# A change to a kernel

A Trainium2 kernel in Tile. Each change is traced through the code before it is run; then its result is given, and at the end why.

## The inputs

From the reference program:

~~~python
D_MODEL = 2048
BATCH = 1
SEQ = 256
DEPTH = 1
N_META = 16
CONV_W = D_MODEL // 2
N_CONV_GROUPS = 16
CONV_K = 3
RWKV_W = D_MODEL // 2
HEAD_N = 64
N_RWKV_HEADS = RWKV_W // HEAD_N
DECAY_LORA = 96
AAA_LORA = 96
GATE_LORA = 256
D_FF = 5632
FFN_K = 3
RMS_EPS = 1e-6
GN_EPS = 64e-5
DECAY_SCALE = math.exp(-0.5)
CONV_COLS = 3 * CONV_W
RWKV_COLS = 3 * RWKV_W + DECAY_LORA + AAA_LORA + GATE_LORA
IN_COLS = CONV_COLS + RWKV_COLS
N_MIXERS = 4
HEAD_DIM = 64
N_HEADS = D_MODEL // HEAD_DIM
N_KV_HEADS = N_HEADS // 4
GQA_GROUP = N_HEADS // N_KV_HEADS
WINDOW = 128
Q_BLOCK = 128
DIFF_HEADS = D_MODEL // (2 * HEAD_DIM)
DIFF_V_DIM = 2 * HEAD_DIM
HGRN_HEAD_DIM = 128
HGRN_HEADS = D_MODEL // HGRN_HEAD_DIM
HGRN_CHUNK = 64
IDX_HEADS = 16
IDX_DIM = 64
TOPK_MAX = 256
CONV_WIDTH = 3
NUM_BUCKETS = 32
MAX_DISTANCE = 128
N_SWA = len(range(0, DEPTH, N_MIXERS))
N_DIFF = len(range(1, DEPTH, N_MIXERS))
N_HGRN = len(range(2, DEPTH, N_MIXERS))
SWA_IN = sum(SWA_SPLITS)
def setup_inputs(seed=0):
    out = dict(first_inputs(seed))
    for name, value in second_inputs(seed + 1).items():
        if name != "x":
            out[name + "_2"] = value
    return out
def setup_inputs(seed=0):
    import zlib
    import numpy as np
    out = dict(_drawn_inputs(seed))
    spreads = {}
    factors = {'w_decay_up': 8.0, 'k_k': 7.489, 'ln_x_b': 3.223, 'swa_sinks_2': 5.346}
    for name, (base, spread) in spreads.items():
        noise = np.random.default_rng([zlib.crc32(name.encode()), seed]).standard_normal(out[name].shape)
        drawn = base * np.exp(spread * noise) if base else spread * noise
        out[name] = __import__('jax').numpy.asarray(drawn.astype(out[name].dtype))
    for name, factor in factors.items():
        out[name] = (out[name] * factor).astype(out[name].dtype)
    return out
~~~

## The kernel

This version passes the check below. Parts that the changes do not touch are left out, as marked.

~~~python
import math
from contextlib import ExitStack
import numpy as np
import concourse.bass as bass
import concourse.tile as tile
from concourse import mybir
from concourse._compat import with_exitstack
F32 = mybir.dt.float32
F32R = mybir.dt.float32r
AF = mybir.ActivationFunctionType
ALU = mybir.AluOpType
AX = mybir.AxisListType
PSUM = bass.MemoryType.PSUM
DRAM = bass.MemoryType.DRAM
P = 128
D = 2048
KB = D // P
SEQ = 256
META = 16
T = SEQ + META
T0 = 14
NT = T - T0
TC = T - 12
DFF = 5632
FB = DFF // P
CW = 1024
RW = 1024
RMS_EPS = 1e-6
GN_EPS = 64e-5
DECAY = math.exp(-0.5)
CH = 64
NCK = 5
NH = 32
LN_SHIFT = 16
PARTS = [(0, 12), (12, 12), (24, 12), (36, 8)]
UK = 2
TABLE_TANH = "exp_and_others"
TABLE_LN = "natural_log_exp_and_others"
TABLE_SILU = "silu_and_others"
class Meter:
    def __init__(self, eng, fixed, per):
        self._eng, self._fixed, self._per = eng, fixed, per
        self.spent = 0.0
    def __getattr__(self, name):
        f = getattr(self._eng, name)
        def call(o, *args, **kw):
            n = 1
            for s in o.shape[1:]:
                n *= s
            per = self._per * (6.0 if name == "reciprocal" else 1.0)
            if name != "dma_start":
                self.spent += self._fixed + per * n
            return f(o, *args, **kw)
        return call
class Weights:
    def __init__(self, nc, act, dve, pools, plan, nraw, nring, dk):
# ... lines 57 to 61 left out
        for w, col, ncols, k0, nk in plan:
            self.starts.append(len(self.units))
            for d in range(0, nk, dk):
                n = min(dk, nk - d)
                self.loads.append((w, col, ncols, k0 + d, n))
                for k in range(0, n, UK):
                    self.units.append((len(self.loads) - 1, k, k0 + d + k, min(UK, n - k), ncols))
        self.starts.append(len(self.units))
        self.raw, self.hi, self.lo = {}, {}, {}
        self.n_load = 0
        self.n_split = 0
    def load_to(self, j):
        while self.n_load < min(len(self.loads), j):
            w, col, ncols, k0, nk = self.loads[self.n_load]
            t = self.raw_pool.tile([P, nk * ncols], F32, tag="raw", name="raw")
            v = t.rearrange("p (k c) -> p k c", c=ncols)
            self.nc.sync.dma_start(v, w[k0 * P:(k0 + nk) * P, col:col + ncols].rearrange("(k p) c -> p k c", p=P))
            self.raw[self.n_load] = t
            self.n_load += 1
    def ensure(self, u):
        last = min(u, len(self.units) - 1)
        while self.n_split <= last:
# ... lines 84 to 87 left out
            hi = self.hi_pool.tile([P, nk * ncols], F32R, tag="hi", name="hi")
            lo = self.lo_pool.tile([P, nk * ncols], F32R, tag="lo", name="lo")
# ... lines 90 to 96 left out
def kernel_body(ctx, tc, a, out, dbg=None):
# ... lines 98 to 101 left out
    def dump(name, ap):
        if name in dbg:
            nc.sync.dma_start(dbg[name], ap)
    V = Meter(nc.vector, 0.07, 1.04e-3)
    A = Meter(nc.scalar, 0.10, 0.84e-3)
    G = Meter(nc.gpsimd, 0.19, 2.0e-3)
    PEM = Meter(nc.tensor, 0.01, 1.67e-3)
# ... lines 109 to 114 left out
    s_in = a["swa_w_in_2"][0]
    s_out = a["swa_w_out_2"][0]
    f_up = a["ffn_w_up_2"][0]
    f_dn = a["ffn_w_down_2"][0]
    stop = dbg.get("stop", 99)
    RC = 3 * CW
    def plan_cols(w, cols, k0=0, nk=KB, ncols=256):
        return [(w, c, ncols, k0, nk) for c in cols]
    order = [("R", 0), ("R", 1), ("C", 0), ("C", 1), ("R", 2), ("R", 3), ("C", 2), ("C", 3)]
    plan1 = [(w_in, RC + 3072, 192, 0, KB), (w_in, RC + 3264, 256, 0, KB)]
    for kind, jj in order:
        if kind == "R":
            plan1 += plan_cols(w_in, [RC + s * RW + jj * 256 for s in (1, 0, 2)])
        else:
            plan1 += plan_cols(w_in, [s * CW + jj * 256 for s in (1, 2, 0)])
    for half in range(2):
        plan1 += plan_cols(w_out, range(0, D, 256), half * 8, 8)
    def plan_ffn(wu, wd):
        pl = []
        for pi, (b0, nb) in enumerate(PARTS):
            for c in range(nb // 2):
                pl += plan_cols(wu, [b0 * P + c * 256, DFF + b0 * P + c * 256])
                if pi > 0 and c == 0:
                    pl += plan_cols(wd, range(0, D, 256), *PARTS[pi - 1])
        b0, nb = PARTS[-1]
        pl += plan_cols(wd, (0, 256), b0, nb - 2)
        pl += plan_cols(wd, (0, 256), b0 + nb - 2, 2)
        pl += plan_cols(wd, range(512, D, 256), b0, nb)
        return pl
    plan2 = plan_ffn(w_gu, w_dn)
    plan2 += plan_cols(s_in, (2048, 2304, 2560, 2816)) + plan_cols(s_in, range(0, D, 256))
    plan2 += plan_cols(s_out, (0, 256), 0, 14) + plan_cols(s_out, (0, 256), 14, 2)
    plan2 += plan_cols(s_out, range(512, D, 256))
    plan2 += plan_ffn(f_up, f_dn)
    right = ExitStack()
    def pool(stack, name, bufs, side=None, **kw):
        return stack.enter_context(tc.tile_pool(name=name, bufs=bufs, side=side, reuse_waits="tile", **kw))
    w1s = ExitStack()
    w1p = [pool(w1s, n, b, side="right") for n, b in (("raw1", 3), ("hi1", 6), ("lo1", 6))]
    mixs = ExitStack()
    mixp = pool(mixs, "mixp", 1, side="right")
    cst = pool(ctx, "cst", 1)
    xs = pool(ctx, "xs", 1)
    hpool = pool(ctx, "hpool", 1)
    dram = ctx.enter_context(tc.tile_pool(name="dscr", bufs=1, space=DRAM))
    acc_ps = ctx.enter_context(tc.tile_pool(name="accps", bufs=4, space=PSUM))
    bg_ps = ctx.enter_context(tc.tile_pool(name="bgps", bufs=4, space=PSUM))
    cur = {"W": Weights(nc, A, V, w1p, plan1, 3, 6, 4), "e": 0, "table": None}
    bg = []
    credit = [0.0, 0.0]
    def step(g):
        try:
            next(g)
        except StopIteration:
            bg.remove(g)
    def step_bg(unit_time):
        pe0 = PEM.spent
        credit[0] = min(2.0, credit[0] + unit_time)
        credit[1] = min(2.0, credit[1] + unit_time)
        for g in list(bg):
# ... lines 175 to 182 left out
            credit[1] -= A.spent - a0 - dp
    held = set()
    def hold(name):
        while name in held:
            yield
        held.add(name)
    def drain(*gs):
        while any(g in bg for g in gs):
            for g in list(bg) if held else gs:
                if g in bg:
                    step(g)
    def bps(name="bg"):
        return bg_ps.tile([P, 512], F32, tag="bg", name=name)
    evicts = []
    def evict(g):
        bg.insert(0, g)
        evicts.append(g)
    def gemm(widths, rhs_h, rhs_l, N, ps=None, start=True, stop=True, stagger=False):
        W, e = cur["W"], cur["e"]
        cur["e"] += 1
        u0, u1 = W.starts[e], W.starts[e + 1]
        k0 = W.units[u0][2]
        kl = W.units[u1 - 1][2] + W.units[u1 - 1][3] - 1
        if ps is None:
            while len(evicts) > 1:
                drain(evicts.pop(0))
            ps = [acc_ps.tile([P, 512], F32, tag="acc", name="acc") for _ in widths]
        cbs = []
        c0 = 0
        for m, pt in zip(widths, ps):
            cbs.append((c0, m, pt))
            c0 += m
        def run(u, some):
            _, _, uk0, unk, _ = W.units[u]
            for k in range(unk):
                kb = uk0 + k
                st = start and kb == k0
                sp = stop and kb == kl
                for c0, m, pt in some:
                    o = pt[:m, :N]
                    hi, lo = W.hi[u][:, k, c0:c0 + m], W.lo[u][:, k, c0:c0 + m]
                    nc.tensor.matmul(o, hi, rhs_h(kb), start=st, stop=False)
                    nc.tensor.matmul(o, hi, rhs_l(kb), start=False, stop=False)
                    nc.tensor.matmul(o, lo, rhs_h(kb), start=False, stop=sp)
            v0, a0 = V.spent, A.spent
            W.ensure(u + W.ahead + 1)
            t = unk * 3 * (N / 2400.0 + 0.0025) * len(some)
            credit[0] -= V.spent - v0
            credit[1] -= A.spent - a0
            step_bg(t)
        if stagger:
            W.ensure(u1 - 1)
            for cb in cbs:
                for u in range(u0, u1):
                    run(u, [cb])
        else:
            for u in range(u0, u1):
                W.ensure(u)
                run(u, cbs)
        for u in range(u0, u1):
            del W.hi[u], W.lo[u]
        return ps
    def need(name):
        if cur["table"] != name:
            nc.scalar.preload_act_table_set(name)
            cur["table"] = name
    def tanh(o, i, **kw):
        need(TABLE_TANH)
        A.activation(o, i, AF.Tanh, **kw)
    def ln_exp(o, i, scale, bias=None):
        need(TABLE_LN)
        A.activation(o, i, AF.Ln, scale=scale)
        if bias is None:
            A.activation(o, o, AF.Exp, scale=-0.5)
        else:
            A.activation(o, o, AF.Exp, scale=-0.5, bias=bias)
    def newton(y, x, half, t):
        A.activation(t, y, AF.Square)
        V.scalar_tensor_tensor(t, x, -half, t, op0=ALU.mult, op1=ALU.mult)
        V.scalar_tensor_tensor(y, t, 1.5, y, op0=ALU.add, op1=ALU.mult)
    def rsqrt_mean(r, ps, t):
        ln_exp(r, ps, 1.0 / D)
        newton(r, ps, 0.5 / D, t)
    def split_x(hi, lo, src):
        A.activation(hi, src, AF.Copy)
        V.tensor_tensor(lo, src, hi.bitcast(F32), op=ALU.subtract)
    ph0s = ExitStack()
    ph0 = pool(ph0s, "ph0", 1)
    cc = cst.tile([P, 384], F32, name="cc")
# ... lines 272 to 275 left out
    xt = [ph0.tile([P, D], F32, name=f"xt{g}") for g in range(2)]
    mt = ph0.tile([META, D], F32, name="mt")
    gr = ph0.tile([KB, P], F32, name="gr")
# ... lines 279 to 285 left out
    ones = cst.tile([P, P], F32, name="ones")
    V.memset(ones, 1.0)
    cvals = cst.tile([P, 4], F32, name="cvals")
# ... lines 289 to 291 left out
    pcol = cst.tile([P, 640], F32, name="pcol")
# ... lines 293 to 295 left out
    def param(name, src, nrows, width=P):
        pidx[name] = n_rows[0]
        off = 0
        while off < nrows:
            t, r = divmod(n_rows[0], P)
            n = min(P - r, nrows - off)
            row_loads.append((t, r, n, width, src, off))
            off += n
            n_rows[0] += n
# ... lines 305 to 319 left out
    def pc(name, i=0, rows=P):
        j = pidx[name] + i
        return pcol[:rows, j:j + 1]
    prow = [ph0.tile([P, P], F32, name=f"prow{t}") for t in range(ptiles)]
    for t in range(ptiles):
# ... lines 325 to 328 left out
    gcol = cst.tile([P, KB], F32, name="gcol")
# ... lines 330 to 332 left out
    xh = xs.tile([P, KB, T], F32R, tag="xh", name="xh")
    xl = xs.tile([P, KB, T], F32R, tag="xl", name="xl")
    h_dram = dram.tile([P, KB, T], F32, name="h_dram")
    hst = ph0.tile([P, KB, T], F32, name="hst")
    def load_x(k):
        pt = bps()
        transpose(pt[:, 0:META], mt[:, k * P:(k + 1) * P], ident[:META, :META])
        for g in range(2):
            transpose(pt[:, META + g * P:META + (g + 1) * P], xt[g][:, k * P:(k + 1) * P], ident)
        gk = gcol[:, k:k + 1]
        A.activation(xh[:, k, :], pt[:, :T], AF.Copy, scale=gk)
        V.scalar_tensor_tensor(xl[:, k, :], pt[:, :T], gk, xh[:, k, :].bitcast(F32), op0=ALU.mult, op1=ALU.subtract)
        if k % 2:
            V.tensor_copy(hst[:, k, :], pt[:, :T])
        else:
            A.activation(hst[:, k, :], pt[:, :T], AF.Copy)
    tb = ph0.tile([33, NH], F32, name="tb")
    ohm = ph0.tile([33, 384], F32, name="ohm")
# ... lines 351 to 353 left out
    dB = dram.tile([NH, 384], F32, name="dB")
# ... lines 355 to 359 left out
    rsb = hpool.tile([P, T], F32, tag="rs", name="rs_in")
    mu1 = cst.tile([P, 28], F32, name="mu1")
    wa_h = cst.tile([P, 16], F32, name="wa_h")
    ka_h = cst.tile([P, 16], F32, name="ka_h")
    def first_gen():
# ... lines 365 to 369 left out
        sst = ph0.tile([P, 3], F32, name="sst")
        junk = ph0.tile([P, D], F32, name="junk")
# ... lines 372 to 375 left out
        for i, (n, off) in enumerate(((META, 0), (P, META), (P, META + P))):
            dg = ph0.tile([P, P], F32, name=f"dg{i}")
# ... lines 378 to 394 left out
        ext = ph0.tile([32, 384], F32, name="ext")
        V.tensor_copy(ext, pe[0:32, 0:384])
        nc.gpsimd.dma_start(dB, ext)
    def mul(name, i=0, rows=P):
        j = pidx[name] + i
        return pcol[:rows, j:j + 1], mu1[:rows, j - pidx["mu_wd"]:j - pidx["mu_wd"] + 1]
    xa = lambda k: xh[:, k, :]
    xb = lambda k: xl[:, k, :]
    xac = lambda k: xh[:, k, 12:T]
    xbc = lambda k: xl[:, k, 12:T]
    fg = first_gen()
    bg.append(fg)
    credit[0] = credit[1] = 1e9
    pz = gemm([96, 96], xa, xb, T)
    drain(fg)
    credit[0] = credit[1] = 0.0
    ph0s.close()
    mixc = mixp.tile([P, 8, NT], F32, tag="m0", name="mixc")
    mixr = mixp.tile([P, 8, NT], F32, tag="m1", name="mixr")
# ... lines 414 to 417 left out
    zs = [rp1.tile([P, T + 1], F32, name=f"z{i}") for i in range(4)]
    for z in zs:
        V.memset(z[:, 0:1], 0.0)
    WL = 17 + 4 * 65
    escan = rp1.tile([P, WL], F32, name="escan")
    wst = [rp1.tile([P, WL], F32, name=f"wst{i}") for i in range(2)]
# ... lines 424 to 427 left out
    ARs = [rp1.tile([P, 2, NCK, 2, CH], F32, name=f"AR{i}") for i in range(2)]
    BKs = [rp1.tile([P, 2, NCK, 2, CH], F32, name=f"BK{i}") for i in range(2)]
    Vs = [rp1.tile([P, 2, NCK * CH], F32, name=f"V{i}") for i in range(2)]
# ... lines 431 to 434 left out
    rs2 = rp1.tile([P, TC], F32, name="rs2c")
    V.tensor_tensor(rs2, rsb[:, 12:], rsb[:, 12:], op=ALU.mult)
    wdt = rp1.tile([96, T], F32, name="wdt")
    adt = rp1.tile([96, T], F32, name="adt")
    sgt = rp1.tile([P, 2, T], F32, name="sgt")
    def meta_main(t):
        return t[:, 0:META], t[:, META:T].rearrange("p (c s) -> p c s", s=CH)
    def slots(t, prev):
        o = 0 if prev else 1
        return t[:, o:o + META], t[:, 17:].rearrange("p (c s) -> p c s", s=65)[:, :, o:o + CH]
    def shift(z, mu, mu_1, dst, rows=P):
        t1 = tmp.tile([P, T], F32, tag="t1", name="t1")
        A.activation(t1[:rows], z[:rows, 1:T + 1], AF.Copy, scale=mu_1)
        V.scalar_tensor_tensor(dst, z[:rows, 0:T], mu, t1[:rows], op0=ALU.mult, op1=ALU.add)
    def wa_gen(pz):
        for i in range(2):
            V.tensor_tensor(zs[i][:96, 1:], pz[i][:96, :T], rsb[:96], op=ALU.mult)
        yield
        m, m1 = mul("mu_wd", 0, 96)
        shift(zs[0], m, m1, wdt, 96)
        tanh(wdt, wdt)
        yield
        m, m1 = mul("mu_ad", 0, 96)
        shift(zs[1], m, m1, adt, 96)
        yield
    def gd_gen(pz):
        for i in range(2):
            V.tensor_tensor(zs[2 + i][:, 1:], pz[i][:, :T], rsb, op=ALU.mult)
        yield
        for i in range(2):
            m, m1 = mul("mu_gd", i)
            t2 = tmp.tile([P, T], F32, tag="k", name="t2")
            shift(zs[2 + i], m, m1, t2)
            tanh(t2, t2, scale=0.5)
            V.tensor_scalar(sgt[:, i, :], t2, 0.5, 0.5, op0=ALU.mult, op1=ALU.add)
            yield
    def co(h):
        return (h % 2) * P + (h // 2) * 64
    def rwkv(jj, ev):
        sl = jj % 2
        AR, BK, Vt = ARs[sl], BKs[sl], Vs[sl]
        wdu = rp2.tile([96, 256], F32, name="wdu")
        aau = rp2.tile([96, 256], F32, name="aau")
        gup = rp2.tile([P, 2, 256], F32, name="gup")
# ... lines 479 to 482 left out
        PC = rp2.tile([P, 2, NCK], F32, name="PC")
        bv = rp2.tile([P, 2, NT], F32, name="bv")
        Pm = [tmp.tile([P, WL], F32, tag="Pm", name="Pm") for _ in range(2)]
# ... lines 486 to 488 left out
        for p in range(2):
# ... lines 490 to 494 left out
            th[p] = tmp.tile([P, T], F32, tag="tw", name="th")
            ta[p] = tmp.tile([P, T], F32, tag="ta", name="ta")
# ... lines 497 to 500 left out
        for p in range(2):
            rec = tmp.tile([P, T], F32, tag="sq", name="rec")
            up = tmp.tile([P, T], F32, tag="t1", name="up")
            dn = tmp.tile([P, T], F32, tag="k", name="dn")
# ... lines 505 to 511 left out
            Pi[p] = tmp.tile([P, WL], F32, tag="Pi", name="Pi")
# ... lines 513 to 529 left out
        for p in range(2):
            j = 2 * jj + p
            kt = tmp.tile([P, T], F32, tag="k", name="kt")
# ... lines 533 to 535 left out
            sq = tmp.tile([P, T], F32, tag="sq", name="sq")
# ... lines 537 to 540 left out
            ssk = tmp.tile([P, T], F32, tag="sq", name="ssk")
            rn = tmp.tile([P, T], F32, tag="rn", name="rn")
            rt2 = tmp.tile([P, T], F32, tag="rt2", name="rt2", bufs=1)
            V.tensor_scalar(ssk, pn[:, :T], 1e-24, None, op0=ALU.max)
            ln_exp(rn, ssk, float(2.0 ** LN_SHIFT), c_ln)
            fac = tmp.tile([P, T], F32, tag="t1", name="fac")
            V.tensor_scalar(fac, ta[p], ka_h[:, j:j + 1], ka_h[:, 8 + j:9 + j], op0=ALU.mult, op1=ALU.add)
            k2[p] = tmp.tile([P, T], F32, tag="k2", name="k2")
# ... lines 549 to 552 left out
            kkn = tmp.tile([P, T], F32, tag="tw", name="kkn")
            V.scalar_tensor_tensor(kkn, kt, pc("k_k", j), rn, op0=ALU.mult, op1=ALU.mult)
            av = tmp.tile([P, T], F32, tag="t1", name="av")
            A.activation(av, ta[p], AF.Copy, scale=0.5, bias=0.5)
            b = tmp.tile([P, T], F32, tag="sq", name="b")
# ... lines 558 to 574 left out
        for p in range(2):
            j = 2 * jj + p
            rt = tmp.tile([P, T], F32, tag="k", name="rt")
# ... lines 578 to 583 left out
            rk = tmp.tile([P, T], F32, tag="sq", name="rk")
# ... lines 585 to 589 left out
            yield
        held.remove("tmp")
        ev["r_done"] = True
        def vgen():
            for p in range(2):
                while "tmp" in held:
                    yield
                j = 2 * jj + p
                m, m1 = mul("mu", 16 + j)
                shift(ev["v"][p], m, m1, Vt[:, p, 48:])
                V.tensor_tensor(bv[:, p, :], bv[:, p, :], Vt[:, p, 48 + T0:], op=ALU.mult)
                yield
        ev["vgen"] = vgen
        AS = rp2.tile([P, NCK, 4, P], F32, name="AS")
        for cs in ((0, 1), (2, 3), (4,)):
            pg = [bps(), bps()]
            for ci, c in enumerate(cs):
                for p in range(2):
                    for hh in range(2):
                        q = (2 * ci + p) * P
                        mm(pg[hh][:, q:q + P], BK[64 * hh:64 * hh + 64, p, c].rearrange("p s t -> p (s t)"),
                           AR[64 * hh:64 * hh + 64, p, c].rearrange("p s t -> p (s t)"), start=True, stop=True)
            nn = len(cs)
            for hh in range(2):
                V.tensor_tensor(AS[:, cs[0]:cs[0] + nn, 2 * hh:2 * hh + 2, :],
                                pg[hh][:, :2 * nn * P].rearrange("p (c h s) -> p c h s", s=P, h=2),
                                gmask[:, None, None, :].to_broadcast([P, nn, 2, P]), op=ALU.mult)
                yield
        yield from hold("inv")
        dA = dram.tile([36, 32, 32], F32, tag="dA", name="dA", bufs=2)
        dX = dram.tile([36, 32, 32], F32, tag="dX", name="dX", bufs=2)
# ... lines 621 to 624 left out
        AU = rp1.tile([36, 32, 32], F32, tag="AU", name="AU")
        X = rp1.tile([36, 32, 32], F32, tag="X", name="X")
# ... lines 627 to 631 left out
        for i in range(31):
            n, m = i + 1, 31 - i
            px = rp1.tile([36, 272], F32, tag="px", name="px")
# ... lines 635 to 644 left out
        TG = rp1.tile([64, 512], F32, name="TG")
# ... lines 646 to 659 left out
        A.activation(AS[0:32, 1:5, :, 32:64].rearrange("i c h t -> i (c h) t"),
                     p21[0:32].rearrange("i (u t) -> i u t", t=32), AF.Copy)
        held.remove("inv")
        yield
        S = None
        Yt = rp2.tile([P, 2, NT], F32, name="Yt")
        def tok(c):
            pt = bps()
            for p in range(2):
                transpose(pt[:, p * P:(p + 1) * P], BK[:, p, c].rearrange("p s t -> p (s t)"), ident)
                mm(pt[64:128, 256 + p * P:256 + (p + 1) * P], Vt[:, p, c * CH:(c + 1) * CH], ident,
                   start=True, stop=True)
            bt = rp2.tile([P, 256], F32, name="bt")
            uv = rp2.tile([P, 256], F32, name="uv")
            A.activation(bt, pt[:, 0:256], AF.Copy)
            A.activation(uv[64:128], pt[64:128, 256:512], AF.Copy)
            V.memset(uv[0:64], 0.0)
            return bt, uv
        nxt = tok(0)
        yield
        for c in range(NCK):
# ... lines 681 to 691 left out
            ws = rp2.tile([64, 2, 128], F32, name="ws")
# ... lines 693 to 704 left out
            if c + 1 < NCK:
# ... lines 706 to 709 left out
                Sn = rp2.tile([P, 2, 64], F32, name="S")
                pv = pS[:, 0:128].rearrange("p (a v) -> p a v", v=64)
                dec = PC[:, :, c:c + 1].to_broadcast([P, 2, 64])
                if S is None:
                    V.tensor_tensor(Sn, pv, dec, op=ALU.mult)
                else:
                    V.tensor_tensor(Sn, pv, S, op=ALU.add)
                    V.tensor_tensor(Sn, Sn, dec, op=ALU.mult)
            tt = 62 if c == 0 else 0
            n = CH - tt
            pY = bps()
# ... lines 721 to 725 left out
            for h in range(4):
                p, hh = h % 2, h // 2
                mm(pY[64 * hh:64 * hh + 64, p * 64:p * 64 + n], uv[:, co(h):co(h) + 64],
                   AS[:, c, h, 64 + tt:128], start=S is None, stop=S is None or p == 1)
            yo = 0 if c == 0 else 2 + (c - 1) * CH
            A.activation(Yt[:, :, yo:yo + n], pY[:, 0:128].rearrange("p (a t) -> p a t", t=64)[:, :, 0:n], AF.Copy)
            if c + 1 < NCK:
                S = Sn
            yield
        yield from hold("tmp")
        for p in range(2):
            j = 2 * jj + p
            pm = bps()
            mm(pm[:, :NT], bones, Yt[:, p, :], start=True, stop=True)
            yc = tmp.tile([P, NT], F32, tag="k", name="yc")
            V.scalar_tensor_tensor(yc, pm[:, :NT], -1.0 / 64, Yt[:, p, :], op0=ALU.mult, op1=ALU.add)
            sq = tmp.tile([P, NT], F32, tag="sq", name="sq2")
# ... lines 743 to 746 left out
            xe = tmp.tile([P, NT], F32, tag="sq", name="xe")
            rs = tmp.tile([P, NT], F32, tag="rn", name="rs2")
            rt2 = tmp.tile([P, NT], F32, tag="rt2", name="rt3", bufs=1)
            V.tensor_scalar(xe, pv[:, :NT], 1.0 / 64, GN_EPS, op0=ALU.mult, op1=ALU.add)
            ln_exp(rs, xe, 1.0)
            yield
            newton(rs, xe, 0.5, rt2)
            V.tensor_tensor(yc, yc, rs, op=ALU.mult)
            yield
            pgt = bps()
# ... lines 757 to 761 left out
            if p:
                held.remove("tmp")
            yield
    def conv_c(zc, pcg):
        for i in range(2):
            V.tensor_tensor(zc[i], pcg[i][:, :TC], rs2, op=ALU.mult)
        yield
    def conv_h(zc, phx, jj):
# ... lines 770 to 772 left out
        for i in range(2):
            j = 2 * jj + i
            t1 = tmp.tile([P, TC], F32, tag="t1c", name="t1c", bufs=1)
# ... lines 776 to 782 left out
    def conv_b(zc, pgb, jj):
        for i in range(2):
            V.tensor_tensor(mixc[:, 2 * jj + i, :], pgb[i][:, 2:TC], zc[i][:, :NT], op=ALU.mult)
        yield
    evict(wa_gen(pz))
    pz = gemm([P, P], xa, xb, T)
    evict(gd_gen(pz))
    rw, evs = {}, {}
    def zev(zz, pz, ev, nm):
        for i in range(2):
            V.tensor_tensor(zz[i][:, 1:], pz[i][:, :T], rsb, op=ALU.mult)
        ev[nm] = zz
        yield
    def z_free(ev, nm, g):
        while ev is not None and nm not in ev and g in bg:
            for o in list(bg) if held else [g]:
                if o in bg:
                    step(o)
    prev = (None, None)
    for kind, jj in order:
        if kind == "R":
            if jj >= 2:
                drain(rw[jj - 2])
            ev = {}
            if jj:
                z_free(evs[jj - 1], "r_done", rw[jj - 1])
            evs[jj] = ev
            rw[jj] = rwkv(jj, ev)
            bg.append(rw[jj])
            for s, nm in enumerate(("k", "r", "v")):
                pz = gemm([P, P], xa, xb, T)
                slot = (s + jj) % 2
                zz = [zs[2 * slot], zs[2 * slot + 1]]
                if nm == "r" and prev[0] is not None:
                    z_free(prev[0], "v_done", prev[1])
                if nm == "v":
                    z_free(ev, "k_done", rw[jj])
                evict(zev(zz, pz, ev, nm))
                if nm == "v":
                    def vg(ev=ev, g=rw[jj]):
                        while "vgen" not in ev or "v" not in ev:
                            yield
                        yield from ev["vgen"]()
                        ev["v_done"] = True
                    vgi = vg()
                    bg.append(vgi)
                    prev = (ev, vgi)
        else:
            zc = [tmp.tile([P, TC], F32, tag="zc", name="zc") for _ in range(2)]
# ... lines 832 to 834 left out
            for g in evicts:
                drain(g)
    cvs = xs.tile([P, 2, 8, NT], F32R, tag="xh", name="cvs")
    hpart = xs.tile([P, KB, NT], F32, tag="xl", name="hpart")
    for k in range(8):
        split_x(cvs[:, 0, k, :], cvs[:, 1, k, :], mixc[:, k, :])
    def ev_part(c, pm):
        for i in range(2):
            if i:
                A.activation(hpart[:, 2 * c + i, :], pm[i][:, :NT], AF.Copy)
            else:
                V.tensor_copy(hpart[:, 2 * c + i, :], pm[i][:, :NT])
        yield
    for c in range(8):
        pm = gemm([P, P], lambda k: cvs[:, 0, k, :], lambda k: cvs[:, 1, k, :], NT)
        evict(ev_part(c, pm))
    drain(*evicts)
    drain(*[rw[jj] for jj in range(4)])
    dump("mixc", mixc)
    dump("mixr", mixr)
# ... lines 855 to 858 left out
    hacc = hpool2.tile([P, KB, NT], F32, tag="hacc", name="hacc")
    sst_ = {}
    def ss_tile(name, n):
        t = hpool2.tile([P, T], F32, tag=name, name=name)
        G.memset(t[:, :n], RMS_EPS * D / P)
        return t[:, :n]
    W2 = Weights(nc, A, V, w2p, plan2, 3, 12, 8)
    rwh = mixp.tile([P, 8, NT], F32R, tag="m0", name="rwh")
    rwl = xs.tile([P, 8, NT], F32R, tag="xh", name="rwl")
# ... lines 868 to 870 left out
    def rstd(sss, n, name):
        pr = bps()
        for i, s in enumerate(sss):
            mm(pr[:, :n], ones, s, start=i == 0, stop=i == len(sss) - 1)
        r = hpool2.tile([P, T], F32, tag=name, name=name)
        t = hpool2.tile([P, T], F32, tag="rtmp", name="rtmp")
        rsqrt_mean(r[:, :n], pr[:, :n], t[:, :n])
        return r[:, :n]
    def square(tp, src, n):
        sq = tp.tile([P, n], F32, tag="sqn", name="sqn", bufs=3)
        A.activation(sq, src, AF.Square)
        return sq
    def ev_sum(acc, k0, pm, n, tp, add, ss, tail):
        for i in range(2):
            k = k0 + i
            if add is None:
                V.tensor_copy(acc[:, k, :], pm[i][:, :n])
            else:
                V.tensor_tensor(acc[:, k, :], add[:, k, :], pm[i][:, :n], op=ALU.add)
            if ss is not None:
                sq = square(tp, acc[:, k, :], n)
                if tail is not None:
                    tail.append(sq)
                else:
                    G.tensor_tensor(ss, ss, sq, op=ALU.add)
            yield
    def resid(acc, sss, hsrc, n, gpost, gpre, tp):
        r = rstd(sss, n, "rpost")
        nh = xs.tile([P, KB, n], F32R, tag="xh", name="nh")
        nl = xs.tile([P, KB, n], F32R, tag="xl", name="nl")
        ss2 = ss_tile("ss2", n)
        sqs = []
        for k in range(KB):
            m1 = tp.tile([P, n], F32, tag="m1", name="m1", bufs=3)
            eng = G if k % 3 else V
            eng.tensor_tensor(m1, acc[:, k, :], r, op=ALU.mult)
            V.scalar_tensor_tensor(acc[:, k, :], m1, pc(*gpost(k)), hsrc(k), op0=ALU.mult, op1=ALU.add)
# ... lines 908 to 911 left out
        def sums():
            for k in range(KB):
                sq = square(tp, acc[:, k, :], n)
                (V if k % 2 else G).tensor_tensor(ss2, ss2, sq, op=ALU.add)
                if k % 2:
                    yield
        g = sums()
        bg.append(g)
        return nh, nl, ss2, g
    def ffn(fp, tp, nh, nl, rs_of, n, N, conv, both, accd):
        nha = lambda k: nh[:, k, :]
        nla = lambda k: nl[:, k, :]
        nhu = lambda k: nh[:, k, n - N:]
        nlu = lambda k: nl[:, k, n - N:]
        fh, fl = {}, {}
        rs = []
        if both:
            zpad = [fp.tile([P, N + 2], F32, name=f"zpad{i}") for i in range(4)]
            for z in zpad:
                V.memset(z[:, 0:2], 0.0)
        def conv3(pz, cidx, slot, dst):
            if both:
                z = zpad[slot]
                V.tensor_tensor(z[:, 2:], pz[:, :N], rs[0], op=ALU.mult)
            else:
                z = tp.tile([P, N + 2], F32, tag="zg", name="zg")
                V.tensor_tensor(z, pz[:, :N + 2], rs[0], op=ALU.mult)
            t = tp.tile([P, N], F32, tag=f"cv{slot // 2}", name="cv", bufs=3)
            A.activation(t, z[:, 2:], AF.Copy, scale=pc(*cidx(2)))
            yield
            V.scalar_tensor_tensor(t, z[:, 1:N + 1], pc(*cidx(1)), t, op0=ALU.mult, op1=ALU.add)
            V.scalar_tensor_tensor(t, z[:, 0:N], pc(*cidx(0)), t, op0=ALU.mult, op1=ALU.add)
            dst.append(t)
        def ev_gate(pg, b, gt):
            if not rs:
                rs.append(rs_of())
            for i in range(2):
                yield from conv3(pg[i], (lambda tap, b=b + i: conv(0, tap, b)), i, gt)
                need(TABLE_SILU)
                A.activation(gt[i], gt[i], AF.Silu)
                yield
        def ev_up(pu, b, gt):
            for i in range(2):
                if both:
                    o = []
                    yield from conv3(pu[i], (lambda tap, b=b + i: conv(1, tap, b)), 2 + i, o)
                    ut = o[0]
                else:
                    ut = tp.tile([P, N], F32, tag="cv1", name="ut", bufs=3)
                    V.tensor_tensor(ut, pu[i][:, :N], rs[0][:, n - N:], op=ALU.mult)
                V.tensor_tensor(ut, ut, gt[i], op=ALU.mult)
                yield
                fh[b + i] = fp.tile([P, N], F32R, tag="fh", name="fh", bufs=14)
                fl[b + i] = fp.tile([P, N], F32R, tag="fl", name="fl", bufs=14)
                split_x(fh[b + i], fl[b + i], ut)
                yield
        fha = lambda k: fh[k]
        fla = lambda k: fl[k]
        ss = ss_tile("ssd", N)
        tail = []
        up_ev = None
        for pi, (b0, nb) in enumerate(PARTS):
            for c in range(nb // 2):
                b = b0 + 2 * c
                gt = []
                evict(ev_gate(gemm([P, P], nha, nla, n), b, gt))
                up_ev = ev_up(gemm([P, P], nhu, nlu, N), b, gt)
                evict(up_ev)
                if pi > 0 and c == 0:
                    for o in range(8):
                        pd = gemm([P, P], fha, fla, N)
                        evict(ev_sum(accd, 2 * o, pd, N, tp, accd if pi > 1 else None, None, None))
        pd0 = gemm([P, P], fha, fla, N, stop=False)
        pd1 = gemm([P, P], fha, fla, N, stop=False)
        drain(up_ev)
        gemm([P, P], fha, fla, N, ps=pd0, start=False)
        evict(ev_sum(accd, 0, pd0, N, tp, accd, ss, None))
        gemm([P, P], fha, fla, N, ps=pd1, start=False)
        evict(ev_sum(accd, 2, pd1, N, tp, accd, ss, None))
        for o in range(2, 8):
            pd = gemm([P, P], fha, fla, N, stagger=o == 7)
            evict(ev_sum(accd, 2 * o, pd, N, tp, accd, ss, tail if o == 7 else None))
        drain(*evicts)
        evicts.clear()
        return [ss] + tail
    N2 = SEQ
    with ExitStack() as st:
        tp = pool(st, "wo", 2)
        ssa = ss_tile("ssa", NT)
        tail = []
        for c in range(8):
            pm = gemm([P, P], lambda k: rwh[:, k - 8, :], lambda k: rwl[:, k - 8, :], NT, stagger=c == 7)
            evict(ev_sum(hacc, 2 * c, pm, NT, tp, hpart, ssa, tail if c == 7 else None))
        drain(*evicts)
        evicts.clear()
        cur["W"], cur["e"] = W2, 0
# ... lines 1008 to 1010 left out
    with ExitStack() as st:
        fp = pool(st, "f1", 1)
        tp = pool(st, "f1t", 2)
        dump("hacc", hacc)
        if stop <= 1:
            return
        hin = [None] * KB
        for k in range(4):
            hin[k] = tp.tile([P, NT], F32, tag="hin", name="hin", bufs=6)
            nc.scalar.dma_start(hin[k], h_dram[:, k, T0:])
        def hsrc(k):
            if k + 4 < KB:
                hin[k + 4] = tp.tile([P, NT], F32, tag="hin", name="hin", bufs=6)
                nc.scalar.dma_start(hin[k + 4], h_dram[:, k + 4, T0:])
            return hin[k]
        W2.ensure(7)
        nh, nl, ss2, sg = resid(hacc, [ssa] + tail, hsrc, NT, lambda k: ("g_post_mix", k),
                                lambda k: ("g_pre_ffn", k), tp)
        def rs_of():
            drain(sg)
            return rstd([ss2], NT, "rpre")
        accd = hp3.tile([P, KB, N2], F32, tag="accd", name="accd")
        ssd = ffn(fp, tp, nh, nl, rs_of, NT, N2, lambda w, tap, b: ("conv_ffn", tap * FB + b), False, accd)
        h1 = hacc[:, :, NT - N2:]
        W2.ensure(W2.starts[cur["e"]] + 7)
        nh, nl, ss2, sg = resid(accd, ssd, lambda k: h1[:, k, :], N2, lambda k: ("g_post_ffn", k),
                                lambda k: ("norm_g", k), tp)
        drain(sg)
    with ExitStack() as st:
        ap = pool(st, "at", 1)
        tp = pool(st, "att", 2)
        nha = lambda k: nh[:, k, :]
        nla = lambda k: nl[:, k, :]
        sink = ap.tile([P, NH], F32, name="sink")
        sk = a["swa_sinks_2"]
        nc.gpsimd.dma_start(sink, bass.AP(tensor=sk.tensor, offset=sk.offset, ap=[[0, P], [1, NH]]))
        biases = {}
        def load_bias(i):
            t = tp.tile([P, 4, 256], F32, tag="bias", name="bias", bufs=2)
            nc.gpsimd.dma_start(t, bass.AP(tensor=dB.tensor, offset=dB.offset + 4 * i * 384,
                                           ap=[[1, P], [384, 4], [1, 256]]))
            biases[i] = t
        kT = ap.tile([P, 8, N2], F32, name="kT")
        vT = ap.tile([P, 4, N2], F32, name="vT")
        vt = ap.tile([P, 2, 512], F32, name="vt")
        of = hpool2.tile([P, KB, N2], F32, tag="hacc", name="of")
        rq = ap.tile([P, N2], F32, name="rq")
        rs = []
        def ev_k(c, pk):
            if not rs:
                rs.append(rstd([ss2], N2, "rpre"))
                V.tensor_scalar(rq, rs[0], 0.125, None, op0=ALU.mult)
            for i in range(2):
                b = 2 * c + i
                for hh in range(2):
                    V.tensor_tensor(kT[64 * hh:64 * hh + 64, 2 * b + hh, :], pk[i][64 * hh:64 * hh + 64, :N2],
                                    rs[0][64 * hh:64 * hh + 64], op=ALU.mult)
                yield
            if c == 1:
# ... lines 1070 to 1073 left out
        def ev_v(c, pv):
            for i in range(2):
                V.tensor_tensor(vT[:, 2 * c + i, :], pv[i][:, :N2], rs[0], op=ALU.mult)
                yield
            if c == 1:
                for g in range(2):
                    pt = bps()
                    for b in range(4):
                        transpose(pt[:, b * P:(b + 1) * P], vT[:, b, g * P:(g + 1) * P], ident)
                    A.activation(vt[:, g, :], pt, AF.Copy)
                    yield
# ... lines 1085 to 1088 left out
        def attn(i, pq):
            r2 = "p (b t) -> p b t"
            qT = tp.tile([P, 2, N2], F32, tag="qT", name="qT")
# ... lines 1092 to 1096 left out
            sb = tp.tile([P, 4, 384], F32, tag="sb", name="sb")
            mx = tp.tile([P, 2, 4], F32, tag="mx", name="mx")
            for x, (q0, nk, dst, boff) in enumerate(((128, 256, 0, 0), (0, 128, 256, 128))):
                pS = [bps(), bps()]
                for pr in range(2):
# ... lines 1102 to 1104 left out
                for hh in range(2):
                    V.tensor_tensor(sb[:, hh:4:2, dst:dst + nk],
                                    pS[hh][:, :2 * nk].rearrange("p (h k) -> p h k", k=nk),
                                    bias[:, hh:4:2, boff:256], op=ALU.add)
                yield
                V.tensor_reduce(mx[:, x, :], sb[:, :, dst:dst + nk], axis=AX.X, op=ALU.max)
                yield
            if i + 2 < 8:
# ... lines 1113 to 1115 left out
            nm = tp.tile([P, 2, 4], F32, tag="nm", name="nm")
            V.tensor_scalar(nm, mx, -1.0, None, op0=ALU.mult)
            es = tp.tile([P, 2, 4], F32, tag="es", name="es")
            V.tensor_tensor(es, skb, mx, op=ALU.subtract)
            den = tp.tile([P, 2, 4], F32, tag="den", name="den")
            need(TABLE_LN)
            A.activation(es, es, AF.Exp)
            yield
            for h in range(4):
                A.activation(sb[:, h, 0:256], sb[:, h, 0:256], AF.Exp, bias=nm[:, 0, h:h + 1],
                             accum_out=den[:, 0, h:h + 1])
                A.activation(sb[:, h, 256:384], sb[:, h, 256:384], AF.Exp, bias=nm[:, 1, h:h + 1],
                             accum_out=den[:, 1, h:h + 1])
                if h % 2:
                    yield
            V.tensor_tensor(den, den, es, op=ALU.add)
            V.reciprocal(den, den)
            for h in range(4):
                V.tensor_scalar(sb[:, h, 0:256], sb[:, h, 0:256], den[:, 0, h:h + 1], None, op0=ALU.mult)
                V.tensor_scalar(sb[:, h, 256:384], sb[:, h, 256:384], den[:, 1, h:h + 1], None, op0=ALU.mult)
                if h == 1:
                    yield
            yield
            PT = tp.tile([P, 4, 384], F32, tag="PT", name="PT", bufs=1)
            for kb in range(3):
                pt = bps()
                for h in range(4):
                    transpose(pt[:, h * P:(h + 1) * P], sb[:, h, kb * P:(kb + 1) * P], ident)
                src = pt.rearrange("p (h q) -> p h q", q=P)
                dst = PT[:, :, (256, 0, 128)[kb]:(256, 0, 128)[kb] + P]
                if kb == 1:
                    V.tensor_copy(dst, src)
                else:
                    A.activation(dst, src, AF.Copy)
                yield
            pO = bps()
            for h in range(4):
                pr, hh = divmod(h, 2)
                o = pO[64 * hh:64 * hh + 64, pr * 256:(pr + 1) * 256]
                mm(o[:, 0:128], vt[:, 0, i * 64:(i + 1) * 64], PT[:, h, 128:256], start=True, stop=True)
                mm(o[:, 128:256], vt[:, 0, i * 64:(i + 1) * 64], PT[:, h, 256:384], start=True, stop=False)
                mm(o[:, 128:256], vt[:, 1, i * 64:(i + 1) * 64], PT[:, h, 0:128], start=False, stop=True)
            V.tensor_copy(of[:, 2 * i:2 * i + 2, :].rearrange("p b (q t) -> p (b q) t", t=P)[:, :, ::-1],
                          pO.rearrange("p (b t) -> p b t", t=P))
            yield
        ags = []
        for i in range(8):
            pq = gemm([P, P], nha, nla, N2)
            g = attn(i, pq)
            ags.append(g)
            evict(g)
            if i >= 1:
                drain(ags[i - 1])
        oh = xs.tile([P, KB, N2], F32R, tag="xh", name="oh")
        ol = xs.tile([P, KB, N2], F32R, tag="xl", name="ol")
        for k in range(14):
            split_x(oh[:, k, :], ol[:, k, :], of[:, k, :])
        oha = lambda k: oh[:, k, :]
        ola = lambda k: ol[:, k, :]
        evicts.clear()
        pm0 = gemm([P, P], oha, ola, N2, stop=False)
        pm1 = gemm([P, P], oha, ola, N2, stop=False)
        drain(*ags)
        for k in range(14, 16):
            split_x(oh[:, k, :], ol[:, k, :], of[:, k, :])
        dump("of", of)
        acc2 = hpool2.tile([P, KB, N2], F32, tag="hacc", name="acc2")
        ss = ss_tile("ssa", N2)
        tail = []
        gemm([P, P], oha, ola, N2, ps=pm0, start=False)
        evict(ev_sum(acc2, 0, pm0, N2, tp, None, ss, None))
        gemm([P, P], oha, ola, N2, ps=pm1, start=False)
        evict(ev_sum(acc2, 2, pm1, N2, tp, None, ss, None))
        for c in range(2, 8):
            pm = gemm([P, P], oha, ola, N2, stagger=c == 7)
            evict(ev_sum(acc2, 2 * c, pm, N2, tp, None, ss, tail if c == 7 else None))
        drain(*evicts)
        evicts.clear()
        W2.ensure(W2.starts[cur["e"]] + 7)
        nh, nl, ss2, sg = resid(acc2, [ss] + tail, lambda k: accd[:, k, :], N2, lambda k: ("norm_g", 16 + k),
                                lambda k: ("norm_g", 32 + k), tp)
        drain(sg)
    h2 = acc2
    dump("h2", h2)
    accf = hp3.tile([P, KB, N2], F32, tag="accd", name="accf")
    with ExitStack() as st:
        fp = pool(st, "f2", 1)
        tp = pool(st, "f2t", 2)
        ssf = ffn(fp, tp, nh, nl, lambda: rstd([ss2], N2, "rpre"), N2, N2,
                  lambda w, tap, b: ("ffn_conv", tap * 2 * FB + w * FB + b), True, accf)
        r = rstd(ssf, N2, "rpost")
        for q in range(4):
            for k in range(4 * q, 4 * q + 4):
                m1 = tp.tile([P, N2], F32, tag="m1", name="m1", bufs=3)
                (G if k % 3 else V).tensor_tensor(m1, accf[:, k, :], r, op=ALU.mult)
                V.scalar_tensor_tensor(accf[:, k, :], m1, pc("norm_g", 48 + k), h2[:, k, :], op0=ALU.mult, op1=ALU.add)
            for g in range(2):
# ... lines 1213 to 1215 left out
                ot = tp.tile([P, 512], F32, tag="ot", name="oto", bufs=4)
                A.activation(ot, pt, AF.Copy)
                nc.sync.dma_start(out[0, g * P:(g + 1) * P, q * 512:(q + 1) * 512], ot)
def constants():
# ... lines 1220 to 1235 left out
    hot[32, ~ok] = 1.0
    return {"c_mat": cm, "c_hot": hot}
_INS = ["x", "meta_tokens", "g_pre_mix", "w_in", "conv_w", "mu_rwkv", "w_decay_up", "w0", "a_up", "a0", "g_up",
        "k_k", "k_a", "r_k", "ln_x_w", "ln_x_b", "w_out", "g_post_mix", "g_pre_ffn", "w_gate_up", "conv_ffn",
        "w_down", "g_post_ffn", "rel_bias_table_2", "norm_g_2", "ffn_w_up_2", "ffn_conv_2", "ffn_w_down_2",
        "swa_w_in_2", "swa_w_out_2", "swa_sinks_2"]
def kernel(**inputs):
    import concourse.bacc as bacc
    from concourse.bass_utils import run_bass_kernel_spmd
    nc = bacc.Bacc("TRN2", target_bir_lowering=False, num_devices=1)
    arrays, aps = {}, {}
    src = {name: np.ascontiguousarray(inputs[name]) for name in _INS}
    src.update(constants())
    for name, arr in src.items():
        arrays[f"in_{name}_dram"] = arr
        aps[name] = nc.dram_tensor(f"in_{name}_dram", arr.shape, mybir.dt.from_np(arr.dtype),
                                   kind="ExternalInput").ap()
    out = nc.dram_tensor("out_0_dram", (1, SEQ, D), F32, kind="ExternalOutput").ap()
    with tile.TileContext(nc) as tc:
        kernel_body(tc, aps, out)
    r = run_bass_kernel_spmd(nc, [arrays], core_ids=[0])
    return r.results[0]["out_0_dram"]
~~~

## The check

Each version is built for the chip and then run in the instruction-level simulator with its race detector on. The run must end, and the outputs must be finite and agree with the reference within bounds. A version can fail by a data race, a semaphore race, a deadlock, NaN or inf, wrong values, a read of memory that it has not written, or a refusal by the build. The simulator fills memory that was never written with NaN and refuses most reads of bytes that still belong to an earlier tile. Tile gives a tile its slot at its first write; tiles of one tag take their slots in the order in which the code first writes them, while other ready work may be reordered; a deadlock over slots is found when the kernel is built. The race detector takes semaphore waits and drains, with what follows from them, as order. Queue order serves between TensorE's matmuls and transposes, except in the row-tile case below; on another engine it does not order a compute instruction's write after an earlier compute instruction's read, whatever the distance. It also counts as data races, when nothing orders them, two engines on one PSUM bank and 32-partition quadrant, reads included; two matmuls from different row tiles of one tiling mode into one bank and quadrant; and two Pool instructions in which different Q7 cores both read or both write the same 16 partitions, the cores being counted from each operand's start partition. A wait on an engine's compute instruction covers its earlier compute instructions. Most reads of SBUF or PSUM bytes last written under another tensor's name are refused, padding included.

## Change 1, to the kernel above

~~~diff
--- before.py
+++ after.py
@@ -143,7 +143,7 @@
         return pl
     plan2 = plan_ffn(w_gu, w_dn)
     plan2 += plan_cols(s_in, (2048, 2304, 2560, 2816)) + plan_cols(s_in, range(0, D, 256))
-    plan2 += plan_cols(s_out, (0, 256), 0, 14) + plan_cols(s_out, (0, 256), 14, 2)
+    plan2 += plan_cols(s_out, (0, 256), 0, 12) + plan_cols(s_out, (0, 256), 12, 4)
     plan2 += plan_cols(s_out, range(512, D, 256))
     plan2 += plan_ffn(f_up, f_dn)
     right = ExitStack()
@@ -929,14 +929,15 @@
             zpad = [fp.tile([P, N + 2], F32, name=f"zpad{i}") for i in range(4)]
             for z in zpad:
                 V.memset(z[:, 0:2], 0.0)
-        def conv3(pz, cidx, slot, dst):
+        def scaled(pz, slot):
             if both:
-                z = zpad[slot]
-                V.tensor_tensor(z[:, 2:], pz[:, :N], rs[0], op=ALU.mult)
-            else:
-                z = tp.tile([P, N + 2], F32, tag="zg", name="zg")
-                V.tensor_tensor(z, pz[:, :N + 2], rs[0], op=ALU.mult)
-            t = tp.tile([P, N], F32, tag=f"cv{slot // 2}", name="cv", bufs=3)
+                V.tensor_tensor(zpad[slot][:, 2:], pz[:, :N], rs[0], op=ALU.mult)
+                return zpad[slot]
+            z = tp.tile([P, N + 2], F32, tag="zg", name="zg")
+            V.tensor_tensor(z, pz[:, :N + 2], rs[0], op=ALU.mult)
+            return z
+        def conv3(z, cidx, tag, dst):
+            t = tp.tile([P, N], F32, tag=tag, name="cv", bufs=3)
             A.activation(t, z[:, 2:], AF.Copy, scale=pc(*cidx(2)))
             yield
             V.scalar_tensor_tensor(t, z[:, 1:N + 1], pc(*cidx(1)), t, op0=ALU.mult, op1=ALU.add)
@@ -945,20 +946,26 @@
         def ev_gate(pg, b, gt):
             if not rs:
                 rs.append(rs_of())
+            zz = [scaled(pg[i], i) for i in range(2)]
+            yield
             for i in range(2):
-                yield from conv3(pg[i], (lambda tap, b=b + i: conv(0, tap, b)), i, gt)
+                yield from conv3(zz[i], (lambda tap, b=b + i: conv(0, tap, b)), "cv0", gt)
                 need(TABLE_SILU)
                 A.activation(gt[i], gt[i], AF.Silu)
                 yield
         def ev_up(pu, b, gt):
+            us = []
+            if both:
+                zz = [scaled(pu[i], 2 + i) for i in range(2)]
+            else:
+                for i in range(2):
+                    us.append(tp.tile([P, N], F32, tag="cv1", name="ut", bufs=3))
+                    V.tensor_tensor(us[i], pu[i][:, :N], rs[0][:, n - N:], op=ALU.mult)
+            yield
             for i in range(2):
                 if both:
-                    o = []
-                    yield from conv3(pu[i], (lambda tap, b=b + i: conv(1, tap, b)), 2 + i, o)
-                    ut = o[0]
-                else:
-                    ut = tp.tile([P, N], F32, tag="cv1", name="ut", bufs=3)
-                    V.tensor_tensor(ut, pu[i][:, :N], rs[0][:, n - N:], op=ALU.mult)
+                    yield from conv3(zz[i], (lambda tap, b=b + i: conv(1, tap, b)), "cv1", us)
+                ut = us[i]
                 V.tensor_tensor(ut, ut, gt[i], op=ALU.mult)
                 yield
                 fh[b + i] = fp.tile([P, N], F32R, tag="fh", name="fh", bufs=14)
@@ -1136,6 +1143,7 @@
                 if h == 1:
                     yield
             yield
+            yield from hold("PT")
             PT = tp.tile([P, 4, 384], F32, tag="PT", name="PT", bufs=1)
             for kb in range(3):
                 pt = bps()
@@ -1155,6 +1163,7 @@
                 mm(o[:, 0:128], vt[:, 0, i * 64:(i + 1) * 64], PT[:, h, 128:256], start=True, stop=True)
                 mm(o[:, 128:256], vt[:, 0, i * 64:(i + 1) * 64], PT[:, h, 256:384], start=True, stop=False)
                 mm(o[:, 128:256], vt[:, 1, i * 64:(i + 1) * 64], PT[:, h, 0:128], start=False, stop=True)
+            held.remove("PT")
             V.tensor_copy(of[:, 2 * i:2 * i + 2, :].rearrange("p b (q t) -> p (b q) t", t=P)[:, :, ::-1],
                           pO.rearrange("p (b t) -> p b t", t=P))
             yield
@@ -1164,11 +1173,11 @@
             g = attn(i, pq)
             ags.append(g)
             evict(g)
-            if i >= 1:
-                drain(ags[i - 1])
+            if i >= 2:
+                drain(ags[i - 2])
         oh = xs.tile([P, KB, N2], F32R, tag="xh", name="oh")
         ol = xs.tile([P, KB, N2], F32R, tag="xl", name="ol")
-        for k in range(14):
+        for k in range(12):
             split_x(oh[:, k, :], ol[:, k, :], of[:, k, :])
         oha = lambda k: oh[:, k, :]
         ola = lambda k: ol[:, k, :]
@@ -1176,7 +1185,7 @@
         pm0 = gemm([P, P], oha, ola, N2, stop=False)
         pm1 = gemm([P, P], oha, ola, N2, stop=False)
         drain(*ags)
-        for k in range(14, 16):
+        for k in range(12, 16):
             split_x(oh[:, k, :], ol[:, k, :], of[:, k, :])
         dump("of", of)
         acc2 = hpool2.tile([P, KB, N2], F32, tag="hacc", name="acc2")
~~~

### Trace

**Step 1. The hunks.**
- `plan2`: the first two `s_out` column blocks split 12 + 4 instead of 14 + 2; raw loads and units of `W2`.
- `scaled`/`conv3`: the PSUM read is pulled out of `conv3`; tags `zg`, `cv0`, `cv1`, buffers `zpad`.
- `ev_gate`: both halves scaled first, then a yield.
- `ev_up`: both halves read first into `zpad[2..3]` or two `cv1` tiles; list `us`.
- `attn`: `hold("PT")` before the one-slot `PT`, `held.remove("PT")` after the last matmul.
- Query loop: `drain(ags[i - 2])` from i = 2.
- `split_x` of `oh`/`ol`: 12 blocks before `pm0`/`pm1`, 4 after `drain(*ags)`.

**Step 2. The plan split.** `W2` is built with `dk` = 8 and `UK` = 2. A block with nk = 12 gives loads of 8 and 4, hence 4 + 2 = 6 units; its tail (k0 = 12, nk = 4) gives one load and 2 units. Before, 14 gave loads of 8 and 6 (7 units) and the tail 1 unit. Both make 8 units and 3 loads per column block. Raw tiles are no larger than 8*256. Inside `gemm`, `k0` = 0 and `kl` = 10 + 2 - 1 = 11 for the head, 12 and 15 for the tail. The number of plan entries is the same, so `cur["e"]` stays aligned.

**Step 3. Does the accumulation stay whole?** The head has `start` at kb = 0 and `stop=False`, so kb 0..11 is accumulated. The tail has `start=False`, adds kb 12..15 and stops at kb == 15 on the `lo` matmul. `pm0` and `pm1` are separate one-bank tiles, so the `has_written` clearing that the Trainium skill's PSUM page describes does not cross between them. The sum covers all 16 blocks once.

**Step 4. Are the `oh` blocks ready?** Heads read `oh`/`ol` blocks 0..11. Block pair 2i, 2i+1 of `of` comes from attn(i), so 0..11 needs attn 0..5. At i = 7 `drain(ags[5])` runs, and earlier ones drained before. Tails read blocks 12..15, split after `drain(*ags)`, which finishes attn 6 and 7. The split counts 12 and 12..16 match the plan's 12 and 4. No unwritten read.

**Step 5. How many attn generators live at once?** In `gemm` for i, `while len(evicts) > 1: drain(evicts.pop(0))` comes first.
- i = 0: `ev_v(1)` remains in `evicts`; attn(0) is put in after.
- i = 1: `ev_v(1)` drains with `held` empty, so attn(0) does not start before `vt` is written. attn(0) steps during the gemm.
- i = 2: `evicts` = [attn 0, attn 1]; attn(0) drains. While it holds `PT`, `drain` steps all of `bg`, so attn(1) may begin.
- i = 7: attn(5) drains, attn(6) steps in the gemm, attn(7) enters. The explicit `drain(ags[5])` finds nothing left.

At most two are unfinished, and the tags `qT`, `sb`, `mx`, `nm`, `es`, `den` have two slots in pool `tp`. Attn(i) first writes after attn(i-2) has issued all its reads, so slots free without a cycle.

**Step 6. Can `PT` (one slot) deadlock?** `hold` adds the name before `tp.tile(... tag="PT")`; the remove follows the last matmul reading `PT`. Another attn at `hold` yields instead of allocating. So the writes and reads of one `PT` all precede the next one's first write in program order. `V.tensor_copy(of...)` after the remove reads `pO`, not `PT`.

**Step 7. Can the hold spin for ever?** In `drain`, `for g in list(bg) if held else gs` steps the holder too, as the holder is in `bg`. In `drain(*ags)` both attn 6 and 7 are stepped either way, so if attn(7), which stands first in `bg`, takes `PT` first, attn(6) merely yields. `step_bg` is partly left out; its printed loop runs over `list(bg)`, and nothing printed loops on one generator while a name is held.

**Step 8. Bias slots.** Tag `bias` has 2 slots; the refill sits under `if i + 2 < 8` (body left out). Attn(i+1) is stepped beside attn(i) only once attn(i) holds `PT`, past its refill point, or in the last stretch with 6 and 7, where the condition is false. The order of refills is unchanged.

**Step 9. Accumulator banks.** `accps` has 4 slots: pq6 takes two, pq7 two, `pm0` the slots of pq6, `pm1` those of pq7. Is a reader still to come when `pm0` starts? Attn(6) can start in gemm 7; attn(7) may start only during `pm0`'s gemm, or at worst in the drain. The printed text shows no dependence of the pq7 reader on `pm1`: it scales a finished product by `rq` into `qT` (lines partly left out). Work on another engine may go ahead of a blocked first write, so VectorE likely reads pq7 and releases it. The `bps` tiles of attn are used and read between yields, so interleaving its generators cannot leave four of them open.

**Step 10. `zg` slots.** In the first FFN `tp` has 2 bufs, and `ev_gate` now writes two `zg` at once. The next gate's pair comes only after this gate drains: at the first gemm after up b's, `evicts` is [gate b, up b], so gate b drains. Both slots' readers (`conv3`) are issued by then. Shapes: `rs[0]` is NT = 258 wide, `z` N + 2 = 258, `pz[:, :258]`. They agree.

**Step 11. `cv0`, `cv1`.** gt[0] and gt[1] use two of three `cv0` slots, until up b; gate b+1 begins at up b+1's gemm, after up b drained. `us` takes two `cv1` slots of three. Both are written before the yield and read within the same generator; the next up's two come after. One third slot plus one released slot serve them, with all readers issued earlier.

**Step 12. `us` with `both`.** `conv3(zz[i], ..., "cv1", us)` appends before `ut = us[i]`, so index i exists. Without `both` two entries exist already. `gt[i]` is filled because gate b drains before up b steps. In `both`, `zpad[0..1]` serve gates and `zpad[2..3]` ups; columns 0:2 stay zero and 2: is rewritten after the prior readers, a dependency Tile tracks. Each scaling instruction has one PSUM input and one SBUF input, legal for VectorE.

**Step 13. Space.** No tag gained slots or width; raw tiles shrink. No sum is needed.

**Step 14. Weighing.** Every suspicion closed. The riskiest new access is the reuse of pq6/pq7 banks by `pm0`/`pm1` while two attn generators remain; the release of each bank waits on its VectorE reader, which is on another engine than the blocked first write. The 12/4 split agrees with `drain(ags[i - 2])`. The forecast is that the version passes.

Verdict before the run: it passes the check (chance of passing: 88 in 100).

### Result

The version passed the check.

## Why change 1 passed

A near version read memory that it had not written, or went out of bounds:

~~~text
RuntimeError: Attempt to read data for sbuf tensor of_17783 (id: 2797) accessed memory that's potentially conflicting with
  - hacc_7136 (line 859, id: 1149)
~~~

From that version to this one:

~~~diff
--- before.py
+++ after.py
@@ -144,5 +144,5 @@
     plan2 = plan_ffn(w_gu, w_dn)
     plan2 += plan_cols(s_in, (2048, 2304, 2560, 2816)) + plan_cols(s_in, range(0, D, 256))
-    plan2 += plan_cols(s_out, (0, 256), 0, 14) + plan_cols(s_out, (0, 256), 14, 2)
+    plan2 += plan_cols(s_out, (0, 256), 0, 12) + plan_cols(s_out, (0, 256), 12, 4)
     plan2 += plan_cols(s_out, range(512, D, 256))
     plan2 += plan_ffn(f_up, f_dn)
@@ -1178,5 +1178,5 @@
         oh = xs.tile([P, KB, N2], F32R, tag="xh", name="oh")
         ol = xs.tile([P, KB, N2], F32R, tag="xl", name="ol")
-        for k in range(14):
+        for k in range(12):
             split_x(oh[:, k, :], ol[:, k, :], of[:, k, :])
         oha = lambda k: oh[:, k, :]
@@ -1186,5 +1186,5 @@
         pm1 = gemm([P, P], oha, ola, N2, stop=False)
         drain(*ags)
-        for k in range(14, 16):
+        for k in range(12, 16):
             split_x(oh[:, k, :], ol[:, k, :], of[:, k, :])
         dump("of", of)
~~~

The weak point is the read of `of` before its writers are issued. `of[:, 2 * i:2 * i + 2, :]` is written at the end of attn(i), and the loop now ends with `drain(ags[i - 2])`, so at i = 7 only attn 0 to 5 are sure to be finished. These write blocks 0 to 11, and `for k in range(12):` reads exactly those. `plan_cols(s_out, (0, 256), 0, 12)` keeps the `pm0` and `pm1` heads to the same 12 blocks. Blocks 12 to 15 are split after `drain(*ags)`, for the tail of 4.

The near version keeps `range(14)` and the 14 + 2 plan. Its split therefore reads blocks 12 and 13, attn(6)'s, before those writes are issued. `of` takes the tag "hacc" in `hpool2`, so the bytes there were last written under `hacc`; the message names `of` and `hacc`. The message gives no index, but the version that passed reads blocks 0 to 11 at the same place, and the only reads of `of` that the repair moves behind `drain(*ags)` are those of blocks 12 and 13, so the fault lies in these.

The original kernel's `drain(ags[i - 1])` finished attn(6) at i = 7, so 14 was safe there. The rule, most reads of bytes last written under another tensor's name are refused, comes from the check and the message; the block count comes from the code.

On a chip. No chip run of this version is shown, and a pass in the simulator leaves that open.

The trace in hindsight. The forecast was right. Step 4 decided it: "0..11 needs attn 0..5", with `drain(ags[5])` at i = 7; step 5's count of live generators supports it. Steps 2 and 3 recount correctly: 6 + 2 units and 3 loads for each column block, every k block summed once.

Step 13 is false in "raw tiles shrink": the head's second load goes from 6*256 to 4*256 columns, but the tail's grows from 2*256 to 4*256. The largest load stays 8*256, so its conclusion on space stands.

Steps 7, 8 and 9 rested partly on left-out lines: `step_bg`, the bias refill and the reader of pq7. The run settles that, in this build, the `PT` hold and the accumulator slots do not deadlock.

To carry over. When a change lets one more generator stay unfinished at a loop's end, recount which blocks the finished ones have written, and check that the next reader and the plan of its matmul stop at that count.
